# A change to a kernel

A Trainium2 kernel in Tile. Each change is traced through the code before it is run; then its result is given, and at the end why.

## The inputs

From the reference program:

~~~python
D_MODEL = 1024
BATCH = 1
SEQ = 4096
DEPTH = 1
N_MIXERS = 4
EPS = 1e-6
NEG = -1e30
BIG = 1e30
T5_BUCKETS = 32
T5_MAX_DIST = 128
ATTN_HEADS = 16
HEAD_DIM = D_MODEL // ATTN_HEADS
KV_HEADS = 4
GQA = ATTN_HEADS // KV_HEADS
Q_BLOCK = 128
SWA_WINDOW = 128
RWKV_HEAD = 64
RWKV_HEADS = D_MODEL // RWKV_HEAD
RWKV_LORA_W = 64
RWKV_LORA_A = 64
RWKV_GN_EPS = 64e-5
NSA_CMP_LEN = 32
NSA_CMP_STRIDE = 16
NSA_CMP_HIDDEN = 128
NSA_SEL_LEN = 64
NSA_TOPK = 16
NSA_WINDOW = 512
NSA_SEL_QCHUNK = 64
LRU_WIDTH = 1280
LRU_BLOCKS = 16
LRU_BLOCK = LRU_WIDTH // LRU_BLOCKS
LRU_C = 8.0
CONV_WIDTH = 4
kernel_name = "hybrid_swa_rwkv7_nsa_rglru_trunk"
~~~

The reference program's inputs, by name, type and shape:

~~~text
x: float32 [1, 4096, 1024]
t5_table: float32 [32, 16]
norm_g: float32 [1, 1024]
final_g: float32 [1024]
a_w_in: float32 [1, 1024, 2560]
a_sinks: float32 [1, 16]
a_w_out: float32 [1, 1024, 1024]
b_mu: float32 [0, 6, 1024]
b_w_in: float32 [0, 1024, 4096]
b_w0: float32 [0, 1024]
b_w1: float32 [0, 1024, 64]
b_w2: float32 [0, 64, 1024]
b_a0: float32 [0, 1024]
b_a1: float32 [0, 1024, 64]
b_a2: float32 [0, 64, 1024]
b_k_k: float32 [0, 1024]
b_k_a: float32 [0, 1024]
b_r_k: float32 [0, 16, 64]
b_lnx_w: float32 [0, 1024]
b_lnx_b: float32 [0, 1024]
b_w_out: float32 [0, 1024, 1024]
c_w_in: float32 [0, 1024, 3632]
c_cmp_pos_k: float32 [0, 32, 64]
c_cmp_k_w1: float32 [0, 2048, 128]
c_cmp_k_w2: float32 [0, 128, 64]
c_cmp_pos_v: float32 [0, 32, 64]
c_cmp_v_w1: float32 [0, 2048, 128]
c_cmp_v_w2: float32 [0, 128, 64]
c_w_out: float32 [0, 1024, 1024]
d_w_in: float32 [0, 1024, 2560]
d_conv_w: float32 [0, 4, 1280]
d_conv_b: float32 [0, 1280]
d_gate_a_w: float32 [0, 16, 80, 80]
d_gate_a_b: float32 [0, 1280]
d_gate_x_w: float32 [0, 16, 80, 80]
d_gate_x_b: float32 [0, 1280]
d_lambda: float32 [0, 1280]
d_w_out: float32 [0, 1280, 1024]
~~~

## The kernel

This version passes the check below. Parts that the changes do not touch are left out, as marked.

~~~python
import math
from contextlib import ExitStack
import numpy as np
import concourse.bass as bass
import concourse.tile as tile
from concourse import mybir
from concourse._compat import with_exitstack
F32 = mybir.dt.float32
F16 = mybir.dt.float16
I32 = mybir.dt.int32
AF = mybir.ActivationFunctionType
OP = mybir.AluOpType
AX = mybir.AxisListType
T = 4096
D = 1024
H = 16
G = 4
HD = 64
P = 128
KC = D // P
TB = 256
NTB = T // TB
WIN = 128
BUCKETS = 32
# ... lines 25 to 27 left out
SX = 2.0 ** 6
SW = 2.0 ** 6
SQ = 2.0 ** 4
SP = 2.0 ** 10
SY = 2.0 ** 2
SO = 2.0 ** 8
PROJ = SX * SW
SCORE = SQ * SQ * math.sqrt(HD)
YS = SY / (SQ * SP * 2.0 * PROJ)
def one_hot_buckets():
    exact = BUCKETS // 2
    hot = np.zeros((BUCKETS, 2 * WIN), np.float32)
    for y in range(2 * WIN):
        d = (WIN - 1 - y) % WIN
        b = d
        if d >= exact:
            b = exact + int(math.log(d / exact) / math.log(MAX_DIST / exact) * (BUCKETS - exact))
            b = min(b, BUCKETS - 1)
        hot[b, y] = 1.0
    return hot
@with_exitstack
def tile_swa_block(ctx, tc, x, xt, t5, norm_g, final_g, w_q, w_kv, w_z, sinks, w_out, hot, out):
    nc = tc.nc
    NQ, NKV = H * HD, G * HD
    const = ctx.enter_context(tc.tile_pool(name="const", bufs=1))
    work = ctx.enter_context(tc.tile_pool(name="work", bufs=1))
# ... lines 54 to 56 left out
    def open_attn():
        start.close()
        pools["attn"] = ctx.enter_context(tc.tile_pool(name="attn", bufs=1, reuse_waits="tile"))
    def atile(shape, dt, tag, bufs):
        return pools["attn"].tile(shape, dt, tag=tag, name=tag, bufs=bufs)
    psum = ctx.enter_context(tc.tile_pool(name="psum", bufs=1, space=bass.MemoryType.PSUM))
    dram = ctx.enter_context(tc.tile_pool(name="dram", bufs=1, space=bass.MemoryType.DRAM))
    def ps(tag, bufs=1, shape=(P, 512), dt=F32):
        return psum.tile(list(shape), dt, tag=tag, name=tag, bufs=bufs)
    gs = const.tile([P, KC], F32, name="gs")
    mhalf = const.tile([P, 1], F32, name="mhalf")
    nc.vector.memset(mhalf, -0.5)
    warm = const.tile([P, 1], F32, name="warm")
    nc.scalar.activation(warm, mhalf, AF.Square)
    xin, xf = {}, {}
    def load_xin(tb):
        xi = work.tile([P, 2, D], F32, tag="xin", name="xin", bufs=1)
        for t in range(2):
            xin[tb, t] = xi[:, t, :]
            r0 = tb * TB + t * P
            nc.sync.dma_start(xin[tb, t], x[r0:r0 + P, :])
    def load_xf(tb):
# ... lines 79 to 108 stand in the diff
        return st
    def factor(name, left, st):
        def blk(i, j):
# ... lines 112 to 121 stand in the diff
        return gs[:, 4 * int(name[1]) - 4 + c:4 * int(name[1]) - 3 + c] if left else SO
    def to_dram(where, c, f, scale):
        w = work.tile([P, 2, 512], F16, tag="op", name="wsp", bufs=4)
        split(w[:, 0], w[:, 1], f, scale)
        nc.scalar.dma_start(where[:, c], w)
    def plain_q(name, c, st):
# ... lines 128 to 134 stand in the diff
        nc.scalar.dma_start(wzs[name], w)
    def plain_o(c):
# ... lines 137 to 169 stand in the diff
        nc.vector.tensor_scalar(pre[:, r, r * HD:(r + 1) * HD], ij, 0.0, -BIG, op0=OP.is_lt, op1=OP.mult)
    nc.vector.tensor_scalar(gs, gs, SW, None, op0=OP.mult)
    xs = {}
    sq = {}
    def x_square(tb, t):
        sq[tb, t] = work.tile([P, 1], F32, tag="rs", name="rs", bufs=2)
        nc.scalar.activation(xin[tb, t], xin[tb, t], AF.Square, accum_out=sq[tb, t])
    def power(s, scale, eps, tag):
        ms = work.tile([P, 1], F32, tag=tag + "ms", name="ms", bufs=2)
        nc.vector.tensor_scalar(ms, s, scale, eps, op0=OP.mult, op1=OP.add)
        rr = work.tile([P, 1], F32, tag=tag + "rr", name="rr", bufs=2)
        nc.gpsimd.tensor_tensor(rr, ms, mhalf, op=OP.pow)
        return rr
    def x_factor(tb):
        for t in range(2):
            xs[tb, t] = power(sq.pop((tb, t)), 1.0 / (D * SX * SX), EPS / (SX * SX), "x")
    rows = {}
    def x_row(tb):
        p = ps("tp", 2)[:, 0:TB]
        for t in range(2):
            nc.tensor.transpose(p[:, t * P:(t + 1) * P], xs[tb, t].to_broadcast([P, P]), ident)
        rows[tb] = p
    def x_scale(tb, i):
        f = xf[tb, i]
        nc.vector.tensor_tensor(f, f, rows[tb][:, None, :].to_broadcast([P, 4, TB]), op=OP.mult)
    XB, XS = {}, {}
# ... lines 196 to 203 stand in the diff
           "t3": ((1, 1), (1, 2), (1, 1)), "t4": ((2, 1), (2, 1), (1, 2))}
    def x_sum(tb, n):
        dst, l, r = (x_blk(tb, *b) for b in SUM[n])
        nc.gpsimd.tensor_tensor(dst, l, r, op=OP.subtract)
    def x_sum_split(tb, n):
# ... lines 209 to 216 stand in the diff
            return XS[tb, name][:, kc, xi, :]
        i, t = int(name[0]) - 1, int(name[1]) - 1
# ... lines 219 to 231 stand in the diff
        return stream("z", name)
    def product_t(tb, left, right, p, place, fresh):
        for c in range(4):
            k = 0
            for kc in range(4):
                for wi, xi in PASSES:
                    nc.tensor.matmul(place(p, c), left(kc, wi)[:, c * P:(c + 1) * P], right_x(tb, right, kc, xi),
                                     start=fresh and c == 0 and k == 0, stop=c == 3 and k == 11,
                                     skip_group_check=not fresh)
                    k += 1
    def place_q(p, c):
        return p.rearrange("p (b s c i) -> p b c s i", b=2, s=2, c=2)[:, c // 2, c % 2]
    def place_z(p, c):
        return p[:, c * P:(c + 1) * P]
    def xx(tb, xi, kc):
        return XB[tb, kc // 4][:, kc % 4, xi, :]
    def proj_k(tb, gp, p):
        k = 0
        for kc in range(KC):
            for wi, xi in PASSES:
                nc.tensor.matmul(p[:, gp * TB:(gp + 1) * TB], wkv[:, kc, wi, gp * P:(gp + 1) * P], xx(tb, xi, kc),
# ... lines 253 to 255 left out
    K = const.tile([P, 2, 2, 2, P + TB], F16, name="K")
    nc.vector.memset(K[:, :, :, :, TB:], 0.0)
    def copy_m(p, scale):
        m = work.tile([P, 512], F32, tag="mc", name="mc", bufs=4)
        nc.scalar.activation(m, p, AF.Copy, scale=scale)
        return m
    def add_m(p, m):
        c = work.tile([P, 512], F32, tag="cc", name="cc", bufs=2)
        nc.vector.tensor_tensor(c, p, m, op=OP.add)
        return c
    def add_mm(a, b):
        c = work.tile([P, 512], F32, tag="cc", name="cc", bufs=2)
        nc.gpsimd.tensor_tensor(c, a, b, op=OP.add)
# ... lines 269 to 291 stand in the diff
            for wi, xi in PASSES:
                nc.tensor.matmul(p[:, t * TB:(t + 1) * TB], xx(tb, xi, kc)[:, t * P:(t + 1) * P],
                                 wkv[:, kc, wi, NKV:], start=k == 0, stop=k == 23)
                k += 1
    VF, DV = {}, {}
    DF = {}
    def evac_v(tb, p):
        v = work.tile([P, 2, 2, NKV], F16, tag="v", name="v", bufs=2)
        V[tb] = v
        pv = p.rearrange("p (t f) -> p t f", t=2)
        f = work.tile([P, 2, NKV], F32, tag="vf", name="vf", bufs=2)
# ... lines 303 to 309 stand in the diff
        if tb:
            nc.gpsimd.tensor_tensor(d[:, 0], f[:, 0], VF[tb - 1][:, 1], op=OP.subtract)
        else:
            nc.gpsimd.tensor_copy(d[:, 0], f[:, 0])
        nc.gpsimd.tensor_tensor(d[:, 1], f[:, 1], f[:, 0], op=OP.subtract)
        DF[tb] = d
    def split_dv(tb):
        d = DF.pop(tb)
# ... lines 318 to 349 stand in the diff
            for r in range(2):
                nc.vector.tensor_scalar(sink[e * HD:(e + 1) * HD, :, r, :], s4[e * HD:(e + 1) * HD, :, :, e], -1.0,
                                        None, op0=OP.mult)
    class Pair:
        def __init__(self, tb, gp, t):
            self.tb, self.gp, self.t = tb, gp, t
            self.first = tb == 0 and t == 0
            self.s, self.pt, self.pm, self.c = {}, {}, {}, None
        def scores(self, e):
            for r in range(2):
                self.half(e, r)
        def half(self, e, r):
            q = Q[self.tb, self.gp, self.t]
            s = ps("s", 2, (P, 2, 256))
            for hp in range(2):
                lhs = q[:, e, (2 * hp + r) * P:(2 * hp + r + 1) * P]
                for hl in range(2):
                    k = K[:, e, hl, self.gp]
                    if r == 0:
                        rhs = k[:, self.t * P:self.t * P + 3 * HD]
                    else:
                        a = k[:, self.t * P + 3 * HD:self.t * P + 4 * HD]
                        rhs = bass.AP(tensor=a.tensor, offset=a.offset, ap=[a.ap[0], [-HD, 3], [1, HD]])
                    nc.tensor.matmul(s[:, hp, 0:3 * HD], lhs, rhs, start=hl == 0, stop=hl == 1)
            self.s[e, r] = s
        def post(self, e):
            g = 2 * self.gp + e
            if not self.c:
                self.c = atile([P, 8, P + 1], F32, "c", 2)
                self.m = work.tile([P, 8], F32, tag="m", name="m", bufs=3)
                self.l = work.tile([P, 8], F32, tag="l", name="l", bufs=3)
                sk = sink[:, 2 * self.gp:2 * self.gp + 2].rearrange("p g r c -> p (g r c)")
                nc.gpsimd.tensor_copy(self.c[:, :, P], sk)
            for r in range(2):
                s = self.s.pop((e, r))
                dst, src = s[:, :, 0:HD], s[:, :, 2 * HD:3 * HD]
                if r:
                    dst, src = src, dst
                nc.vector.copy_predicated(dst, sel[:, None, :].to_broadcast([P, 2, HD]), src)
                for hp in range(2):
                    u = 4 * e + 2 * r + hp
                    b = bias[:, 2 * g + hp, (1 - r) * HD:(1 - r) * HD + P]
                    sv = s[:, hp, r * HD:r * HD + P]
                    cu = self.c[:, u, :P]
                    if self.first:
                        nc.vector.tensor_tensor(cu, sv, b, op=OP.add)
                        sv, b = cu, pre[:, r, :]
                    nc.vector.tensor_tensor_reduce(out=cu, in0=sv, in1=b, scale=-1.0 / SCORE,
                                                   scalar=sink[:, g, r, hp:hp + 1], op0=OP.add, op1=OP.min,
                                                   accum_out=self.m[:, u:u + 1])
        def exps(self, e):
            for u in range(4 * e, 4 * e + 4):
                cu = self.c[:, u, :]
                nc.scalar.activation(cu, cu, AF.Exp, bias=self.m[:, u:u + 1], scale=-1.0,
                                     accum_out=self.l[:, u:u + 1])
# ... lines 405 to 416 stand in the diff
            for u in range(4):
# ... lines 418 to 430 stand in the diff
            if self.first:
                todo = [(self.pm, V[tb], 0)]
            else:
                todo = [(self.pt, V[tb] if t else V[tb - 1], 1 - t), (self.pm, DV[tb], t)]
            n = 3 * len(todo)
            k = 0
            for w, v, vt in todo:
                for vi, pi in PASSES:
                    for e in range(2):
                        g = 2 * self.gp + e
                        nc.tensor.matmul(o[e * HD:(e + 1) * HD, :], v[:, vt, vi, g * HD:(g + 1) * HD], w[e][:, pi],
                                         start=k == 0, stop=k == n - 1)
                    k += 1
            self.o = o
        def gate(self):
            y = atile([P, 512], F32, f"y{self.gp}{self.t}", 1)
            nc.vector.scalar_tensor_tensor(y, self.o, YS, Z[self.tb, self.gp, self.t], op0=OP.mult, op1=OP.mult)
            Y[self.tb, self.t, self.gp] = y
    Y = {}
    R = {}
    def load_r(tb):
        r = atile([P, 2, D], F32, "r", 1)
        for t in range(2):
            R[tb, t] = r[:, t, :]
            r0 = tb * TB + t * P
            nc.sync.dma_start(R[tb, t], x[r0:r0 + P, :])
    YO = {}
    YSUM = {"s1": ((1, 0), (1, 0), (1, 1), OP.add), "s2": ((1, 0), (1, 0), (0, 0), OP.subtract),
            "s4": ((0, 1), (0, 1), (1, 0), OP.subtract), "s3": ((1, 0), (1, 1), (1, 0), OP.subtract)}
    def sum_y(tb, name):
        dst, l, r, op = YSUM[name]
        nc.gpsimd.tensor_tensor(Y[(tb, *dst)], Y[(tb, *l)], Y[(tb, *r)], op=op)
# ... lines 463 to 470 stand in the diff
            for wi, yi in PASSES:
                nc.tensor.matmul(p, YO[left][:, yi, c * P:(c + 1) * P], right(c, wi), start=fresh and k == 0,
                                 stop=k == 11, skip_group_check=not fresh)
                k += 1
    def res(tb, t, eh):
        return R[tb, t][:, eh * 512:(eh + 1) * 512]
    CS = 1.0 / (SY * SO)
    def add_p(tb, t, eh, p):
        r = res(tb, t, eh)
        nc.vector.scalar_tensor_tensor(r, p, CS, r, op0=OP.mult, op1=OP.add)
    def add_c(tb, t, eh, m):
        r = res(tb, t, eh)
        nc.gpsimd.tensor_tensor(r, r, m, op=OP.add)
    def out_square(tb, t):
        junk = work.tile([P, D], F16, tag="op", name="junk", bufs=4)
        sq["o", tb, t] = work.tile([P, 1], F32, tag="ss", name="ss", bufs=2)
        nc.scalar.activation(junk, R[tb, t], AF.Square, accum_out=sq["o", tb, t])
    def out_factor(tb, t):
        R[tb, t, "rr"] = power(sq.pop(("o", tb, t)), 1.0 / D, EPS, "o")
    def out_store(tb, t):
        r = R[tb, t]
        nc.vector.scalar_tensor_tensor(r, r, R[tb, t, "rr"], gf, op0=OP.mult, op1=OP.mult)
        r0 = tb * TB + t * P
# ... lines 494 to 503 stand in the diff
        return banks[key]
# ... lines 505 to 519 stand in the diff
        def copy(name):
            return lambda p: keep.update({name: copy_m(p, 1.0)})
        def add(name, m):
            return lambda p: keep.update({name: add_m(p, keep[m])})
# ... lines 524 to 533 stand in the diff
                if k == 1:
                    bank((key, b), names[b])
# ... lines 536 to 542 stand in the diff
              lambda gp, t, p: done(tb, gp, t, p))
    STEADY = {
        "q": (0, 1, 3, 5, 6, 4, 9), "k": (7, 8), "v": (10, 12), "z": (11, 13, 14, 15, 17, 16, 20),
        "o": (43, 44, 46, 48, 49, 47, 52),
        "qplain": (0, 1, 2, 3, 4, 5, 6, 6), "zplain": (11, 13, 14, 15, 16, 17, 20, 20),
        "oplain": (43, 44, 46, 47, 48, 49, 50, 50),
        "qp22": 9, "qs11": 7, "qs12": 6, "qs22": 15, "vd": 14, "dv": 18,
        "zp22": 20, "zs11": 18, "zs12": 29, "zs22": 26,
        "op": (50, 48, 49, 55), "on": (52, 56), "om": (54, 58), "os": (58, 61), "res": 40,
        "ysum": {"s1": 41, "s2": 43, "s4": 44, "s3": 46},
        "ysplit": {"11": 40, "s1": 42, "12": 41, "s2": 44, "s4": 45, "s3": 47, "22": 49},
        "yplain": {"11": 40, "12": 41, "21": 44, "22": 45},
        "pairs": {(0, 0): (10, 11, 14, 20, 22, 12, 13, 17, 18, 20, 25, 27),
                  (1, 0): (16, 17, 21, 22, 27, 18, 21, 23, 24, 26, 29, 31),
                  (0, 1): (22, 23, 25, 26, 33, 24, 25, 28, 29, 32, 36, 38),
                  (1, 1): (26, 28, 30, 35, 37, 29, 30, 33, 35, 37, 39, 40)},
        "xload": 5, "xq": (11, 11), "xm": 12, "xr": 13, "xscale": (14, 14), "xsplit": (16, 19),
        "xsum": {"t1": 17, "t2": 22, "t3": 26, "t4": 27},
        "xsumsplit": {"t1": 19, "t2": 24, "t3": 29, "t4": 28},
    }
    SHORT = (0, 1, 2, 3, 5, 2, 3, 4, 5, 7, 8, 9)
# ... lines 564 to 575 stand in the diff
        plan = {0: FIRST, NTB - 2: NEXT_TO_LAST, NTB - 1: LAST}.get(tb, STEADY)
        def there(v):
# ... lines 578 to 596 stand in the diff
                if tb:
                    at("load", s, load_s, "z", b, wzs[b])
            plain_t(slots, tb, "z", "abca" if tb == 0 else "baba", left_z, place_z, done_z)
        else:
            for n, s in enumerate(S["z"]):
                at("load", s - 4, load_s, "z", LEFT[n], wzs[LEFT[n]])
            chain_t(S, tb, "z", "bac", left_z, place_z, done_z)
        for (gp, t), (sc0, po0, ex0, no0, tu0, sc1, po1, ex1, no1, tu1, va, ga) in S["pairs"].items():
            pr = Pair(tb, gp, t)
            for e, (sc, po, ex, no, tu) in enumerate(((sc0, po0, ex0, no0, tu0), (sc1, po1, ex1, no1, tu1))):
# ... lines 607 to 614 stand in the diff
            slots = S["oplain"]
# ... lines 616 to 622 stand in the diff
                  lambda t, eh, p: add_p(tb, t, eh, p))
        else:
            for n, s in enumerate(S["o"]):
                at("load", s - 4, load_s, "o", RIGHT[n], wos[RIGHT[n]])
# ... lines 627 to 647 stand in the diff
            for t in range(2):
                at("soft", S["xq"][t], x_square, tb + 1, t)
# ... lines 650 to 695 stand in the diff
                for f in work_of[s][n]:
                    f()
    emit(range(STATIC))
    with tc.manual_schedule(engines={mybir.EngineType.PE, mybir.EngineType.Activation, mybir.EngineType.DVE,
                                     mybir.EngineType.Pool}):
        emit(range(STATIC, total))
def kernel(**inputs):
    import concourse.bacc as bacc
    from concourse.bass_utils import run_bass_kernel_spmd
    nc = bacc.Bacc("TRN2", target_bir_lowering=False, num_devices=1, dynamic_dma_scratch_size=1024)
    arrays, args = {}, []
    def give(name, a):
        a = np.ascontiguousarray(a)
        arrays[name] = a
        args.append(nc.dram_tensor(name, a.shape, mybir.dt.from_np(a.dtype), kind="ExternalInput").ap())
    def rows(a):
        return np.asarray(a, np.float32)
    x = rows(inputs["x"]).reshape(T, D)
    w = rows(inputs["a_w_in"]).reshape(D, -1)
    nq, nkv = H * HD, G * HD
    def heads(a):
        return a.reshape(D, 2, 2, H // G, HD).transpose(0, 1, 3, 2, 4).reshape(D, nq)
    give("in_x", x)
    give("in_xt", x.reshape(NTB, TB, KC, P).transpose(0, 3, 2, 1))
# ... lines 720 to 724 left out
    give("in_a_sinks", rows(inputs["a_sinks"]).reshape(H))
    give("in_wo", rows(inputs["a_w_out"]).reshape(2, 2, H // G, HD, D).transpose(0, 2, 1, 3, 4).reshape(nq, D))
    give("in_hot", one_hot_buckets())
    args.append(nc.dram_tensor("out_0", (T, D), F32, kind="ExternalOutput").ap())
# ... lines 729 to 731 left out
    return np.asarray(r.results[0]["out_0"]).reshape(1, T, D)
~~~

## The check

Each version is built for the chip and then run in the instruction-level simulator with its race detector on. The run must end, and the outputs must be finite and agree with the reference within bounds. A version can fail by a data race, a semaphore race, a deadlock, NaN or inf, wrong values, a read of memory that it has not written, or a refusal by the build. The simulator fills memory that was never written with NaN and refuses most reads of bytes that still belong to an earlier tile. Tile gives a tile its slot at its first write; tiles of one tag take their slots in the order in which the code first writes them, while other ready work may be reordered; a deadlock over slots is found when the kernel is built. The race detector takes semaphore waits and drains, with what follows from them, as order. Queue order serves between TensorE's matmuls and transposes, except in the row-tile case below; on another engine it does not order a compute instruction's write after an earlier compute instruction's read, whatever the distance. It also counts as data races, when nothing orders them, two engines on one PSUM bank and 32-partition quadrant, reads included; two matmuls from different row tiles of one tiling mode into one bank and quadrant; and two Pool instructions in which different Q7 cores both read or both write the same 16 partitions, the cores being counted from each operand's start partition. A wait on an engine's compute instruction covers its earlier compute instructions. Most reads of SBUF or PSUM bytes last written under another tensor's name are refused, padding included.

## Change 1, to the kernel above

~~~diff
--- before.py
+++ after.py
@@ -79,30 +79,39 @@
         for i in range(2):
             xf[tb, i] = work.tile([P, 4, TB], F32, tag="xf", name="xf", bufs=2)
             nc.sync.dma_start(xf[tb, i], xt[tb, :, 4 * i:4 * i + 4, :])
+    EARLY = 8
+    def load_kv(kc):
+        st = work.tile([P, 512], F32, tag=("q00", "q01", "q10", "q11", "z00", "z01", "z10", "z11")[kc], name="wst",
+                       bufs=1)
+        nc.sync.dma_start(st, w_kv[kc * P:(kc + 1) * P, :])
+        return st
+    kv = [load_kv(kc) for kc in range(EARLY)]
     load_xin(0)
+    th = const.tile([BUCKETS, H], F32, name="th")
+    nc.sync.dma_start(th, t5)
+    hb = work.tile([BUCKETS, 2 * WIN], F32, tag="mc", name="hb", bufs=4)
+    nc.sync.dma_start(hb, hot)
     load_xf(0)
     nc.scalar.dma_start(gs, norm_g.rearrange("(c p) -> p c", p=P))
+    s1 = const.tile([P, H], F32, name="s1")
+    nc.scalar.dma_start(s1, bass.AP(tensor=sinks.tensor, offset=sinks.offset, ap=[[0, P], [1, H]]))
     ORDER = (("11", "X"), ("s1", "Z"), ("s2", "X"), ("12", "W"), ("s3", "X"), ("s4", "Z"), ("22", "X"))
     LEFT = ("11", "s1", "s2", "12", "s3", "s4", "22")
     RIGHT = ("11", "t1", "t2", "21", "t3", "22", "t4")
-    PLAIN = {"q": 2, "z": 3, "o": 3}
+    PLAIN = {"q": 2, "z": 2, "o": 2}
     BLOCKS = ("11", "12", "21", "22")
-    NRES = 6
-    STATIC = 105
+    STATIC = 30
+    SUMS = 12
+    FIFTH = 5
     HOME = {"11": 0, "21": 1, "22": 2, "12": 3}
-    wq = [const.tile([P, 4, 2, 512], F16, name=f"wq{n}") for n in range(NRES)]
+    wq = [const.tile([P, 4, 2, 512], F16, name=f"wq{n}") for n in range(4)]
     wkv = const.tile([P, KC, 2, 512], F16, name="wkv")
-    wqs = {n: dram.tile([P, 4, 2, 512], F16, name=f"wqs{n}") for n in range(NRES, 7)}
+    wqs = {n: dram.tile([P, 4, 2, 512], F16, name=f"wqs{n}") for n in range(4, 7)}
     wzs = {n: dram.tile([P, 4, 2, 512], F16, name=f"wzs{n}") for n in set(LEFT) | set(BLOCKS)}
     wos = {n: dram.tile([P, 4, 2, 512], F16, name=f"wos{n}") for n in set(RIGHT) | set(BLOCKS)}
     def split(hi, lo, f, scale):
         nc.scalar.activation(hi, f, AF.Copy, scale=scale)
         nc.vector.scalar_tensor_tensor(lo, f, scale, hi, op0=OP.mult, op1=OP.subtract)
-    def load_kv(kc):
-        st = work.tile([P, 512], F32, tag=("q00", "q01", "q10", "q11", "z00", "z01", "z10", "z11")[kc], name="wst",
-                       bufs=1)
-        nc.sync.dma_start(st, w_kv[kc * P:(kc + 1) * P, :])
-        return st
     def load_pair(w, c, st):
         for j in range(2):
             nc.sync.dma_start(st[:, j, :], w[(4 * j + c) * P:(4 * j + c + 1) * P, :])
@@ -112,10 +121,10 @@
             return st[:, j - 1, (i - 1) * 512:i * 512] if left else st[:, i - 1, (j - 1) * 512:j * 512]
         if name[0] not in "st":
             return blk(int(name[0]), int(name[1]))
-        dst, l, r, op = {"s1": ((2, 1), (2, 1), (2, 2), OP.add), "s2": ((2, 1), (2, 1), (1, 1), OP.subtract),
-                         "s3": ((1, 1), (2, 2), (2, 1), OP.subtract), "s4": ((1, 2), (1, 2), (2, 1), OP.subtract),
-                         "t1": ((1, 2), (1, 2), (1, 1), OP.subtract), "t2": ((1, 2), (2, 2), (1, 2), OP.subtract),
-                         "t3": ((1, 1), (1, 2), (1, 1), OP.subtract), "t4": ((2, 1), (2, 1), (1, 2), OP.subtract)}[name]
+        dst, l, r, op = {"s1": ((2, 1), (2, 1), (2, 2), OP.add), "s2": ((1, 1), (2, 1), (1, 1), OP.subtract),
+                         "s3": ((2, 2), (2, 2), (1, 1), OP.subtract), "s4": ((1, 2), (1, 2), (1, 1), OP.subtract),
+                         "t1": ((1, 2), (1, 2), (1, 1), OP.subtract), "t2": ((2, 2), (2, 2), (1, 2), OP.subtract),
+                         "t3": ((1, 1), (2, 2), (1, 1), OP.subtract), "t4": ((2, 1), (2, 1), (2, 2), OP.subtract)}[name]
         nc.gpsimd.tensor_tensor(blk(*dst), blk(*l), blk(*r), op=op)
         return blk(*dst)
     def g_of(name, left, c):
@@ -128,7 +137,7 @@
         w = wq[HOME[name]]
         split(w[:, c, 0], w[:, c, 1], factor(name, True, st), g_of(name, True, c))
     def plain_z(name, raw):
-        w = work.tile([P, 4, 2, 512], F16, tag="ws", name="ws", bufs=3)
+        w = work.tile([P, 4, 2, 512], F16, tag="ws", name="ws", bufs=4)
         for c in range(4):
             split(w[:, c, 0], w[:, c, 1], factor(name, True, raw[c]), g_of(name, True, c))
         WS["z", name] = w
@@ -137,33 +146,46 @@
         st = load_pair(w_out, c, atile([P, 2, D], F32, "r", 1))
         for name in BLOCKS:
             to_dram(wos[name], c, factor(name, False, st), SO)
-    def sums(w, c, left, to):
-        st = work.tile([P, 2, D], F32, tag="xin", name="wst", bufs=1)
-        load_pair(w, c, st)
+    def sums(s, w, c, left, to):
+        keep = []
+        def load():
+            keep.append(load_pair(w, c, work.tile([P, 2, D], F32, tag="stage", name="wst", bufs=1)))
+        def scale(j):
+            nc.scalar.activation(keep[0][:, j, :], keep[0][:, j, :], AF.Copy, scale=gs[:, 4 * j + c:4 * j + c + 1])
+        at("load", s, load)
         if left:
             for j in range(2):
-                nc.scalar.activation(st[:, j, :], st[:, j, :], AF.Copy, scale=gs[:, 4 * j + c:4 * j + c + 1])
-        for n, name in enumerate(LEFT if left else RIGHT):
-            if name[0] in "st":
-                to(n, name, c, factor(name, left, st))
-    def sum_q(n, name, c, f):
-        split(wq[n][:, c, 0], wq[n][:, c, 1], f, 1.0)
-    def sum_z(n, name, c, f):
-        to_dram(wzs[name], c, f, 1.0)
-    def sum_o(n, name, c, f):
-        to_dram(wos[name], c, f, SO)
-    ji = const.tile([P, P], I32, name="ji")
+                at("high", s + 3, scale, j)
+        for i, (n, name) in enumerate((n, name) for n, name in enumerate(LEFT if left else RIGHT) if name[0] in "st"):
+            at("sum", s + 4 + i // 2, lambda name=name: keep.append(factor(name, left, keep[0])))
+            at_split(s + 5 + i // 2, lambda n=n, name=name, i=i: to(s + 5 + i // 2, n, name, c, keep[1 + i]))
+    def sum_to(s, where, c, f, scale):
+        w = work.tile([P, 2, 512], F16, tag="wsp", name="wsp", bufs=2)
+        nc.scalar.activation(w[:, 0], f, AF.Copy, scale=scale)
+        at("soft", s + 1, lambda: nc.scalar.dma_start(where[:, c], w))
+        return lambda: nc.vector.scalar_tensor_tensor(w[:, 1], f, scale, w[:, 0], op0=OP.mult, op1=OP.subtract)
+    def sum_q(s, n, name, c, f):
+        if n >= 4:
+            return sum_to(s, wqs[n], c, f, 1.0)
+        w = wq[n]
+        nc.scalar.activation(w[:, c, 0], f, AF.Copy)
+        return lambda: nc.vector.tensor_tensor(w[:, c, 1], f, w[:, c, 0], op=OP.subtract)
+    def sum_z(s, n, name, c, f):
+        return sum_to(s, wzs[name], c, f, 1.0)
+    def sum_o(s, n, name, c, f):
+        return sum_to(s, wos[name], c, f, SO)
+    ji = work.tile([P, 512], I32, tag="mc", name="ji", bufs=4)[:, :P]
     nc.gpsimd.iota(ji, pattern=[[1, P]], base=0, channel_multiplier=-1)
     ident = const.tile([P, P], F32, name="ident")
     nc.vector.tensor_scalar(ident, ji, 0.0, None, op0=OP.is_equal)
     own_m = const.tile([P, P], F16, name="own_m")
     nc.vector.tensor_scalar(own_m, ji, 0.0, None, op0=OP.is_ge)
-    ij = const.tile([P, HD], I32, name="ij")
+    ij = work.tile([P, 512], I32, tag="mc", name="ij", bufs=4)[:, :HD]
     for a in range(2):
         nc.gpsimd.iota(ij[a * HD:(a + 1) * HD], pattern=[[-1, HD]], base=0, channel_multiplier=1)
     sel = const.tile([P, HD], I32, name="sel")
     nc.vector.tensor_scalar(sel, ij, 0.0, None, op0=OP.is_ge)
-    pre = const.tile([P, 2, P], F32, name="pre")
+    pre = work.tile([P, 4, P], F32, tag="xt4", name="pre", bufs=1)
     nc.vector.memset(pre[:, 0, HD:], -BIG)
     nc.vector.memset(pre[:, 1, :HD], 0.0)
     for r in range(2):
@@ -196,8 +218,8 @@
     def x_split(tb, i):
         d = work.tile([P, 4, 2, TB], F16, tag=f"xb{i}", name="xb", bufs=1)
         nc.scalar.activation(d[:, :, 0, :], xf[tb, i], AF.Copy)
-        nc.vector.tensor_tensor(d[:, :, 1, :], xf[tb, i], d[:, :, 0, :], op=OP.subtract)
         XB[tb, i] = d
+        return lambda: nc.vector.tensor_tensor(d[:, :, 1, :], xf[tb, i], d[:, :, 0, :], op=OP.subtract)
     def x_blk(tb, i, j):
         return xf[tb, i - 1][:, :, (j - 1) * P:j * P]
     SUM = {"t1": ((1, 2), (1, 2), (1, 1)), "t2": ((1, 2), (2, 2), (1, 2)),
@@ -209,8 +231,8 @@
         s = x_blk(tb, *SUM[n][0])
         d = work.tile([P, 4, 2, P], F16, tag=f"x{n}", name="xs", bufs=1)
         nc.scalar.activation(d[:, :, 0, :], s, AF.Copy)
-        nc.vector.tensor_tensor(d[:, :, 1, :], s, d[:, :, 0, :], op=OP.subtract)
         XS[tb, n] = d
+        return lambda: nc.vector.tensor_tensor(d[:, :, 1, :], s, d[:, :, 0, :], op=OP.subtract)
     PASSES = ((0, 0), (0, 1), (1, 0))
     def right_x(tb, name, kc, xi):
         if name[0] == "t":
@@ -219,13 +241,17 @@
         return XB[tb, i][:, kc, xi, t * P:(t + 1) * P]
     WS = {}
     def load_s(key, name, src):
-        WS[key, name] = work.tile([P, 4, 2, 512], F16, tag="ws", name="ws", bufs=3)
+        WS[key, name] = work.tile([P, 4, 2, 512], F16, tag="ws", name="ws", bufs=4)
         nc.sync.dma_start(WS[key, name], src)
     def stream(key, name):
         return lambda kc, wi: WS[key, name][:, kc, wi, :]
     def left_q(name):
         n = LEFT.index(name)
-        return (lambda kc, wi: wq[n][:, kc, wi, :]) if n < NRES else stream("q", name)
+        return (lambda kc, wi: wq[n][:, kc, wi, :]) if n < len(wq) else stream("q", name)
+    def load_fifth():
+        w = work.tile([P, 4, 2, 512], F16, tag="stage", name="wq4", bufs=1)
+        nc.sync.dma_start(w, wqs[4])
+        wq.append(w)
     def left_q_plain(name):
         return lambda kc, wi: wq[HOME[name]][:, kc, wi, :]
     def left_z(name):
@@ -269,23 +295,31 @@
         return c
     def done_q(tb, gp, t, f):
         q = work.tile([P, 2, 512], F16, tag=f"q{gp}{t}", name="q", bufs=1)
+        half = [slice(e * HD, (e + 1) * HD) for e in range(2)]
         for e in range(2):
-            own, other = slice(e * HD, (e + 1) * HD), slice((1 - e) * HD, (2 - e) * HD)
-            nc.scalar.activation(q[own, e], f[own], AF.Copy, scale=SQ / PROJ)
-            nc.vector.scalar_tensor_tensor(q[other, e], f[own], SQ / PROJ, q[own, e], op0=OP.mult, op1=OP.subtract)
+            nc.scalar.activation(q[half[e], e], f[half[e]], AF.Copy, scale=SQ / PROJ)
         Q[tb, gp, t] = q
+        def low():
+            for e in range(2):
+                nc.vector.scalar_tensor_tensor(q[half[1 - e], e], f[half[e]], SQ / PROJ, q[half[e], e], op0=OP.mult,
+                                               op1=OP.subtract)
+        return low
+    def shift_k(tb):
+        nc.vector.tensor_copy(K[:, :, :, :, 0:P], K[:, :, :, :, TB:])
     def evac_k(tb, p):
-        nc.vector.tensor_copy(K[:, :, :, :, 0:P], K[:, :, :, :, TB:])
         pv = p.rearrange("p (g t) -> p g t", g=2)
         half = [slice(e * HD, (e + 1) * HD) for e in range(2)]
         for e in range(2):
-            hi, lo = (K[half[e], e, hl, :, P:] for hl in range(2))
-            nc.scalar.activation(hi, pv[half[e]], AF.Copy, scale=SQ / PROJ)
-            nc.vector.scalar_tensor_tensor(lo, pv[half[e]], SQ / PROJ, hi, op0=OP.mult, op1=OP.subtract)
+            nc.scalar.activation(K[half[e], e, 0, :, P:], pv[half[e]], AF.Copy, scale=SQ / PROJ)
         for e in range(2):
-            other = half[1 - e]
-            nc.scalar.activation(K[other, e, 0, :, P:], pv[half[e]], AF.Copy, scale=SQ / PROJ)
-            nc.vector.tensor_copy(K[other, e, 1, :, P:], K[half[e], e, 1, :, P:])
+            nc.vector.scalar_tensor_tensor(K[half[e], e, 1, :, P:], pv[half[e]], SQ / PROJ, K[half[e], e, 0, :, P:],
+                                           op0=OP.mult, op1=OP.subtract)
+        for e in range(2):
+            nc.scalar.activation(K[half[1 - e], e, 0, :, P:], K[half[e], e, 0, :, P:], AF.Copy)
+        def low():
+            for e in range(2):
+                nc.vector.tensor_copy(K[half[1 - e], e, 1, :, P:], K[half[e], e, 1, :, P:])
+        return low
     def proj_v(tb, t, p):
         k = 0
         for kc in range(KC):
@@ -303,7 +337,7 @@
         VF[tb] = f
         nc.scalar.activation(f, pv, AF.Copy, scale=SQ / PROJ)
         nc.scalar.activation(v[:, :, 0, :], pv, AF.Copy, scale=SQ / PROJ)
-        nc.vector.scalar_tensor_tensor(v[:, :, 1, :], pv, SQ / PROJ, v[:, :, 0, :], op0=OP.mult, op1=OP.subtract)
+        return lambda: nc.vector.tensor_tensor(v[:, :, 1, :], f, v[:, :, 0, :], op=OP.subtract)
     def diff_v(tb):
         f = VF[tb]
         d = work.tile([P, 2, NKV], F32, tag="mc", name="df", bufs=4)
@@ -318,32 +352,26 @@
         dv = work.tile([P, 2, 2, NKV], F16, tag="dv", name="dv", bufs=2)
         DV[tb] = dv
         nc.scalar.activation(dv[:, :, 0, :], d, AF.Copy)
-        nc.vector.tensor_tensor(dv[:, :, 1, :], d, dv[:, :, 0, :], op=OP.subtract)
+        return lambda: nc.vector.tensor_tensor(dv[:, :, 1, :], d, dv[:, :, 0, :], op=OP.subtract)
     def done_z(tb, gp, t, f):
         z = work.tile([P, 512], F32, tag=f"z{gp}{t}", name="z", bufs=1)
         nc.scalar.activation(z, f, AF.Tanh, scale=0.5 / PROJ)
-        nc.vector.scalar_tensor_tensor(z, z, 1.0, f, op0=OP.add, op1=OP.mult)
         Z[tb, gp, t] = z
+        return lambda: nc.vector.scalar_tensor_tensor(z, z, 1.0, f, op0=OP.add, op1=OP.mult)
     bias = const.tile([P, H // 2, HD + P], F32, name="bias")
     sink = const.tile([P, G, 2, 2], F32, name="sink")
     gf = const.tile([P, D], F32, name="gf")
     def make_bias():
-        th = const.tile([BUCKETS, H], F32, name="th")
-        nc.sync.dma_start(th, t5)
-        hb = work.tile([BUCKETS, 2 * WIN], F32, tag="mc", name="hb", bufs=4)
-        nc.sync.dma_start(hb, hot)
-        s1 = const.tile([P, H], F32, name="s1")
-        nc.sync.dma_start(s1, bass.AP(tensor=sinks.tensor, offset=sinks.offset, ap=[[0, P], [1, H]]))
         pe = ps("tp", 2)
         nc.tensor.matmul(pe[:H, :2 * WIN], th, hb, start=True, stop=True)
         row = work.tile([H, 2 * WIN], F32, tag="cc", name="row", bufs=2)
         nc.vector.tensor_scalar(row, pe[:H, :2 * WIN], SCORE, None, op0=OP.mult)
-        scr = dram.tile([H, HD, 2 * WIN], F32, name="scr")
-        nc.sync.dma_start(scr, row[:, None, :].to_broadcast([H, HD, 2 * WIN]))
+        scr = dram.tile([H, 2 * WIN], F32, name="scr")
+        nc.scalar.dma_start(scr, row)
         for e in range(2):
-            src = bass.AP(tensor=scr.tensor, offset=scr.offset + e * HD * 2 * WIN + HD - 1,
-                          ap=[[2 * WIN - 1, HD], [2 * HD * 2 * WIN, H // 2], [1, HD + P]])
-            nc.sync.dma_start(bias[e * HD:(e + 1) * HD], src)
+            src = bass.AP(tensor=scr.tensor, offset=scr.offset + e * 2 * WIN + HD - 1,
+                          ap=[[-1, HD], [2 * 2 * WIN, H // 2], [1, HD + P]])
+            nc.scalar.dma_start(bias[e * HD:(e + 1) * HD], src)
         nc.sync.dma_start(gf, bass.AP(tensor=final_g.tensor, offset=final_g.offset, ap=[[0, P], [1, D]]))
         s4 = s1.rearrange("p (g c e) -> p g c e", g=G, c=2)
         for e in range(2):
@@ -405,12 +433,13 @@
         def normalise(self, e):
             rl = work.tile([P, 4], F32, tag="rl", name="rl", bufs=3)
             nc.vector.reciprocal(rl, self.l[:, 4 * e:4 * e + 4])
-            for u in range(4):
-                cu = self.c[:, 4 * e + u, :P]
-                if u % 2:
-                    nc.scalar.activation(cu, cu, AF.Copy, scale=rl[:, u:u + 1])
-                else:
-                    nc.vector.tensor_scalar(cu, cu, rl[:, u:u + 1], None, op0=OP.mult)
+            cu = [self.c[:, 4 * e + u, :P] for u in range(4)]
+            for u in (0, 2):
+                nc.vector.tensor_scalar(cu[u], cu[u], rl[:, u:u + 1], None, op0=OP.mult)
+            def odd():
+                for u in (1, 3):
+                    nc.scalar.activation(cu[u], cu[u], AF.Copy, scale=rl[:, u:u + 1])
+            return odd
         def turn(self, e):
             p = ps("tp", 2)
             pv = p.rearrange("p (h q) -> p h q", h=4)
@@ -418,13 +447,15 @@
                 r, hp = divmod(u, 2)
                 nc.tensor.transpose(pv[:, 2 * hp:2 * hp + 2, r * HD:(r + 1) * HD], self.c[:, 4 * e + u, :P], ident)
             w = atile([P, 2, 512], F16, f"pt{e}", 1)
+            m = atile([P, 2, 512], F16, f"pm{e}", 1)
+            self.pt[e], self.pm[e] = w, m
             nc.scalar.activation(w[:, 0], p, AF.Copy, scale=SP)
-            nc.vector.scalar_tensor_tensor(w[:, 1], p, SP, w[:, 0], op0=OP.mult, op1=OP.subtract)
-            self.pt[e] = w
-            self.pm[e] = atile([P, 2, 512], F16, f"pm{e}", 1)
-            nc.vector.tensor_tensor(self.pm[e].rearrange("p l (h q) -> p (l h) q", h=4),
-                                    w.rearrange("p l (h q) -> p (l h) q", h=4),
-                                    own_m[:, None, :].to_broadcast([P, 8, P]), op=OP.mult)
+            def low():
+                nc.vector.scalar_tensor_tensor(w[:, 1], p, SP, w[:, 0], op0=OP.mult, op1=OP.subtract)
+                nc.vector.tensor_tensor(m.rearrange("p l (h q) -> p (l h) q", h=4),
+                                        w.rearrange("p l (h q) -> p (l h) q", h=4),
+                                        own_m[:, None, :].to_broadcast([P, 8, P]), op=OP.mult)
+            return low
         def values(self):
             o = ps("o")
             tb, t = self.tb, self.t
@@ -463,8 +494,9 @@
     def split_y(tb, name):
         s = Y[(tb, *YSUM[name][0])] if name in YSUM else Y[tb, int(name[0]) - 1, int(name[1]) - 1]
         YO[name] = work.tile([P, 2, 512], F16, tag="op", name="yo", bufs=4)
-        nc.scalar.activation(YO[name][:, 0], s, AF.Copy)
-        nc.vector.tensor_tensor(YO[name][:, 1], s, YO[name][:, 0], op=OP.subtract)
+        yo = YO[name]
+        nc.scalar.activation(yo[:, 0], s, AF.Copy)
+        return lambda: nc.vector.tensor_tensor(yo[:, 1], s, yo[:, 0], op=OP.subtract)
     def product_o(left, right, p, fresh):
         k = 0
         for c in range(4):
@@ -494,10 +526,16 @@
         nc.sync.dma_start(out[r0:r0 + P, :], r)
     SLOTS = 25
     total = SLOTS * (NTB + 1) + 30
-    PHASES = ("bank", "attn", "sum", "split", "soft", "load", "main", "scores")
+    PHASES = ("bank", "attn", "sum", "norm", "turn", "high", "move", "low", "soft", "load", "main", "scores")
     work_of = [{n: [] for n in PHASES} for _ in range(total)]
     def at(phase, s, f, *a):
         work_of[s][phase].append(lambda: f(*a))
+    def at_two(first, second, s, f, *a):
+        rest = []
+        at(first, s, lambda: rest.append(f(*a)))
+        at(second, s, lambda: rest[0]())
+    def at_split(s, f, *a):
+        at_two("high", "low", s, f, *a)
     banks = {}
     def bank(key, name):
         banks[key] = ps(f"p{name}")
@@ -505,15 +543,20 @@
     def filler(slots, key, name, f, evac):
         at("main", slots[0], lambda: f(0, bank(key, name)))
         at("main", slots[1], lambda: f(1, banks[key]))
-        at("bank", slots[1] + 1, lambda: evac(banks[key]))
-    def chain(slots, key, names, f, steps):
+        at_two("bank", "low", slots[1] + 1, lambda: evac(banks[key]))
+    def chain(slots, key, names, f, steps, last_low):
         def go(n):
             b = "XZW".index(ORDER[n][1])
             p = bank((key, b), names[b]) if n in (0, 1, 3) else banks[key, b]
             f(n, p)
         for n, s in enumerate(slots):
             at("main", s, go, n)
-            at("bank", s + 1, lambda n=n: steps[n](banks[key, "XZW".index(ORDER[n][1])]))
+            def empty(n=n):
+                return steps[n](banks[key, "XZW".index(ORDER[n][1])])
+            if n == 6 and last_low:
+                at_two("bank", "low", s + 1, empty)
+            else:
+                at("bank", s + 1, empty)
     def chain_t(S, tb, key, names, left, place, done):
         keep = {}
         k = key
@@ -524,10 +567,10 @@
         steps = [copy("m1"), copy("m5"), copy("u2"), add("11", "m1"), copy("u3"), add("12", "u2"),
                  lambda p: done(tb, 1, 0, p)]
         chain(S[k], (key, tb), names,
-              lambda n, p: product_t(tb, left(LEFT[n]), RIGHT[n], p, place, n in (0, 1, 3)), steps)
+              lambda n, p: product_t(tb, left(LEFT[n]), RIGHT[n], p, place, n in (0, 1, 3)), steps, True)
         at("sum", S[k + "p22"], lambda: keep.update({"22": add_mm(keep["u3"], keep["m5"])}))
         for gp, t in ((0, 0), (0, 1), (1, 1)):
-            at("split", S[f"{k}s{gp + 1}{t + 1}"], lambda gp=gp, t=t: done(tb, gp, t, keep[f"{gp + 1}{t + 1}"]))
+            at_split(S[f"{k}s{gp + 1}{t + 1}"], lambda gp=gp, t=t: done(tb, gp, t, keep[f"{gp + 1}{t + 1}"]))
     def plain(slots, key, names, f, done):
         for b, (i, j) in enumerate(((1, 1), (1, 2), (2, 1), (2, 2))):
             def go(k, b=b, i=i, j=j):
@@ -536,7 +579,9 @@
                 f(i, j, k, banks[key, b], k == 1)
             for k in (1, 2):
                 at("main", slots[2 * b + k - 1], go, k)
-            at("bank", slots[2 * b + 1] + 1, lambda b=b, i=i, j=j: done(i - 1, j - 1, banks[key, b]))
+            def empty(b=b, i=i, j=j):
+                return done(i - 1, j - 1, banks[key, b]) or (lambda: None)
+            at_two("bank", "low", slots[2 * b + 1] + 1, empty)
     def plain_t(slots, tb, key, names, left, place, done):
         plain(slots, (key, tb), names,
               lambda i, j, k, p, fresh: product_t(tb, left(f"{i}{k}"), f"{k}{j}", p, place, fresh),
@@ -564,12 +609,14 @@
     def moved(pairs, by):
         return {p: tuple(s + d for s in v) for (p, v), d in zip(pairs.items(), by)}
     FIRST = dict(STEADY, k=(0, 1), v=(2, 3), qplain=(4, 5, 6, 7, 8, 9, 10, 10), vd=5, dv=6,
-                 zplain=(11, 12, 13, 14, 15, 16, 17, 17), xload=8, pairs=moved(STEADY["pairs"], (7, 5, 4, 2)))
+                 zplain=(11, 12, 13, 14, 15, 16, 17, 17), xload=8, pairs=moved(STEADY["pairs"], (2, 2, 2, 1)))
     LAST = dict(STEADY, vd=13, dv=15, zs12=18, zp22=19, zs22=20,
                 pairs={p: tuple(s + d for d in SHORT) for p, s in zip(STEADY["pairs"], (11, 14, 17, 20))},
                 o=(31, 32, 33, 35, 36, 34, 37), op=(34, 35, 35, 37), on=(37, 38), om=(38, 39), os=(38, 39), res=32,
                 ysum={"s1": 30, "s2": 31, "s4": 32, "s3": 33},
                 ysplit={"11": 29, "s1": 30, "12": 31, "s2": 31, "s4": 32, "s3": 34, "22": 34})
+    PLAIN_X = dict(xsplit=(21, 22), xsum={"t1": 22, "t2": 24, "t3": 26, "t4": 27},
+                   xsumsplit={"t1": 23, "t2": 25, "t3": 29, "t4": 28})
     NEXT_TO_LAST = dict(STEADY, op=(49, 48, 47, 51), on=(50, 54), om=(51, 55), os=(52, 56))
     def block(tb):
         s0 = SLOTS * tb
@@ -578,19 +625,22 @@
             if isinstance(v, dict):
                 return {k: there(a) for k, a in v.items()}
             return tuple(s0 + s for s in v) if isinstance(v, tuple) else s0 + v
+        isplain = {n: tb < m for n, m in PLAIN.items()}
+        if isplain["z"]:
+            plan = dict(plan, **PLAIN_X)
         S = {k: there(v) for k, v in plan.items()}
-        isplain = {n: tb < m for n, m in PLAIN.items()}
         if isplain["q"]:
             plain_t(S["qplain"], tb, "q", "cabc" if tb == 0 else "abca", left_q_plain, place_q, done_q)
         else:
-            for n in range(NRES, 7):
+            for n in range(4 if tb < FIFTH else 5, 7):
                 at("load", S["q"][n] - 4, load_s, "q", LEFT[n], wqs[n])
             chain_t(S, tb, "q", "abc", left_q, place_q, done_q)
+        at("attn", S["k"][1], shift_k, tb)
         filler(S["k"], ("k", tb), "a" if tb == 0 else "b", lambda a, p: proj_k(tb, a, p),
                lambda p: evac_k(tb, p))
         filler(S["v"], ("v", tb), "b" if tb == 0 else "c", lambda a, p: proj_v(tb, a, p), lambda p: evac_v(tb, p))
         at("sum", S["vd"], diff_v, tb)
-        at("split", S["dv"], split_dv, tb)
+        at_split(S["dv"], split_dv, tb)
         if isplain["z"]:
             slots = S["zplain"]
             for b, s in zip(BLOCKS, (slots[0] - 4, slots[0] - 3, slots[4] - 4, slots[5] - 4)):
@@ -607,8 +657,8 @@
                 at("scores", sc, pr.scores, e)
                 at("attn", po, pr.post, e)
                 at("soft", ex, pr.exps, e)
-                at("soft", no, pr.normalise, e)
-                at("attn", tu, pr.turn, e)
+                at_two("norm", "soft", no, pr.normalise, e)
+                at_two("turn", "low", tu, pr.turn, e)
             at("attn", va, pr.values)
             at("attn", ga, pr.gate)
         if isplain["o"]:
@@ -616,7 +666,7 @@
             for n, (b, s) in enumerate(zip(("11", "21", "12", "22") * 2, slots)):
                 at("load", s - 4, load_s, ("o", n), b, wos[b])
             for b, s in S["yplain"].items():
-                at("split", s, split_y, tb, b)
+                at_split(s, split_y, tb, b)
             plain(slots, ("o", tb), "cbac" if tb + 1 < PLAIN["z"] else "cabc",
                   lambda i, j, k, p, fresh: product_o(f"{i}{k}", stream(("o", 4 * i + 2 * j + k - 7), f"{k}{j}"), p,
                                                       fresh),
@@ -627,21 +677,21 @@
             for n, s in S["ysum"].items():
                 at("sum", s, sum_y, tb, n)
             for n, s in S["ysplit"].items():
-                at("split", s, split_y, tb, n)
+                at_split(s, split_y, tb, n)
             keep = {}
             def copy(name):
                 return lambda p: keep.update({name: copy_m(p, CS)})
             steps = [copy(0), copy(1), copy(2), lambda p: add_p(tb, 0, 0, p), copy(3), lambda p: add_p(tb, 0, 1, p),
                      lambda p: add_p(tb, 1, 0, p)]
             chain(S["o"], ("o", tb), "cab", lambda n, p: product_o(LEFT[n], stream("o", RIGHT[n]), p, n in (0, 1, 3)),
-                  steps)
+                  steps, False)
             for i, (t, eh) in enumerate(((0, 0), (1, 1), (0, 1), (1, 1))):
                 at("sum", S["op"][i], lambda i=i, t=t, eh=eh: add_c(tb, t, eh, keep[i]))
         at("load", S["res"], load_r, tb)
         for t in range(2):
             at("soft", S["on"][t], out_square, tb, t)
             at("attn", S["om"][t], out_factor, tb, t)
-            at("split", S["os"][t], out_store, tb, t)
+            at("move", S["os"][t], out_store, tb, t)
         if tb + 1 < NTB:
             at("load", S["xload"], load_xin, tb + 1)
             at("load", S["xload"], load_xf, tb + 1)
@@ -650,46 +700,47 @@
             at("attn", S["xm"], x_factor, tb + 1)
             at("attn", S["xr"], x_row, tb + 1)
             for i in range(2):
-                at("split", S["xscale"][i], x_scale, tb + 1, i)
-                at("split", S["xsplit"][i], x_split, tb + 1, i)
+                at("move", S["xscale"][i], x_scale, tb + 1, i)
+                at_split(S["xsplit"][i], x_split, tb + 1, i)
             if tb + 1 >= min(PLAIN["q"], PLAIN["z"]):
                 for n in SUM:
                     at("sum", S["xsum"][n], x_sum, tb + 1, n)
-                    at("split", S["xsumsplit"][n], x_sum_split, tb + 1, n)
+                    at_split(S["xsumsplit"][n], x_sum_split, tb + 1, n)
     for tb in range(NTB):
         block(tb)
+    make_bias()
     for t in range(2):
         x_square(0, t)
     x_factor(0)
     x_row(0)
     for i in range(2):
         x_scale(0, i)
-    kv = [load_kv(kc) for kc in range(KC)]
+    kv += [load_kv(kc) for kc in range(EARLY, KC)]
     raw = {}
     for c in range(4):
-        st = (work.tile([P, 2, D], F32, tag="ws", name="wst", bufs=3) if c < 3 else
+        st = (work.tile([P, 2, D], F32, tag="ws", name="wst", bufs=4) if c < 3 else
               ramp.tile([P, 2, D], F32, tag="raw3", name="wst", bufs=1))
         raw["q", c] = load_pair(w_q, c, st)
     for c in range(3):
         raw["z", c] = load_pair(w_z, c, ramp.tile([P, 2, D], F32, tag=f"raw{c}", name="wst", bufs=1))
     for i in range(2):
-        x_split(0, i)
         for kc in range(4 * i, 4 * i + 4):
             split(wkv[:, kc, 0], wkv[:, kc, 1], kv[kc], gs[:, kc:kc + 1])
+        x_split(0, i)()
     for name in BLOCKS:
         for c in range(4):
             plain_q(name, c, raw["q", c])
     raw["z", 3] = load_pair(w_z, 3, ramp.tile([P, 2, D], F32, tag="raw3", name="wst", bufs=1))
     for n, name in enumerate(BLOCKS):
-        at("split", (6, 7, 9, 11)[n], lambda name=name: plain_z(name, [raw["z", c] for c in range(4)]))
-    at("load", 8, make_bias)
-    work_of[18]["bank"].insert(0, open_attn)
+        at("move", (6, 7, 9, 11)[n], lambda name=name: plain_z(name, [raw["z", c] for c in range(4)]))
+    work_of[12]["bank"].insert(0, open_attn)
     at("load", 12, lambda: nc.sync.dma_start(wqs[6], wq[HOME["22"]]))
     for c in range(4):
-        at("split", (18, 22, 25, 28)[c], plain_o, c)
-        at("soft", SLOTS + (13, 17, 21, 25)[c], sums, w_q, c, True, sum_q)
-        at("soft", 2 * SLOTS + (13, 17, 21, 25)[c], sums, w_z, c, True, sum_z)
-        at("soft", 3 * SLOTS + (13, 17, 21, 25)[c], sums, w_out, c, False, sum_o)
+        at("move", (18, 22, 25, 28)[c], plain_o, c)
+        sums(SUMS + 6 * c, w_q, c, True, sum_q)
+        sums(SUMS + 24 + 6 * c, w_z, c, True, sum_z)
+        sums(SUMS + 48 + 6 * c, w_out, c, False, sum_o)
+    at("load", SLOTS * FIFTH - 10, load_fifth)
     def emit(slots):
         for s in slots:
             for n in PHASES:
~~~

### Trace

1. The diff, hunk by hunk.
- Prologue: `load_kv` moves up, and `th`, `hb` and `s1` load early. `PLAIN` becomes 2, 2, 2. `STATIC` is 30, `SUMS` 12, `FIFTH` 5. `wq` shrinks to four tiles, with `wqs` 4 to 6 in DRAM.
- `factor`: new destination blocks. `plain_z` and `load_s`: tag "ws" has 4 bufs.
- `sums`: spread over slots, using tags "stage" (1 buf) and "wsp" (2 bufs). `ji`/`ij` move to "mc", `pre` to "xt4".
- `x_split`, `x_sum_split`, `done_q`, `evac_k`, `evac_v`, `split_dv`, `done_z`, `normalise`, `turn`, `split_y`: the second half is returned as a closure. `shift_k` is new.
- `make_bias`: `scr` loses its HD copies, and the read steps by -1.
- Scheduler: new `PHASES`, `at_two`, `at_split`. FIRST pairs come earlier, `PLAIN_X` is new, `open_attn` moves to slot 12, `load_fifth` goes to slot 115.

2. Do the new in-place sums still give the same values? `s1`: block 21 becomes a21+a22. `s2`: block 11 becomes s1-a11. `s3`: block 22 becomes a22-s2 = a11-a21. `s4`: block 12 becomes a12-s2. The old `s3` was a22 minus s2 held in 21, which is the same. For the right side, t1 is in 12, t2 = b22-t1 in 22, t3 = t2-b11 = b22-b12 in 11, and t4 = b21-t2 in 21. All four agree with the old lines, and no sum's block is overwritten by a later sum.

3. Is the bias read in range? The element is `HD - 1 - p + j` in a row of 256, with p to 63 and j to 191. That runs from 0 to 254. The old step `2 * WIN - 1` over identical rows gave the same element. The rearrangement holds.

4. Does `shift_k` move K too early? For a steady block it runs in "attn" at relative slot 8. The previous block's last scores, (1,1) at 29, are relative slot 4, and FIRST's moved ones are 5. At tb 0 it runs at slot 1 and copies zeros from `nc.vector.memset(K[:, :, :, :, TB:], 0.0)`, before `evac_k` in slot 2. `pre` in "xt4" is last used by tb 0 posts, in slot 23; the first `x_sum_split` of t4 is in slot 25 + 28 = 53. Both close.

5. Where do the sums fall? `sums(SUMS + 6 * c, w_q, ...)` gives s = 12, 18, 24, 30. For z, s = 36, 42, 48, 54; for o, 60, 66, 72, 78. Each loads at s, scales at s+3, forms i = 0, 1 in "sum" of s+4 and i = 2, 3 in s+5. It splits i = 0, 1 in "high"/"low" of s+5 and i = 2, 3 in s+6. The last read of "stage" (s+6, low) precedes the next load (s+6, load), so one buffer serves. `load_fifth` at 115 comes after 84. No trouble with "stage".

6. Does "wsp" rotate? `sum_to` allocates `work.tile([P, 2, 512], F16, tag="wsp", name="wsp", bufs=2)`. It writes the tile at once by `nc.scalar.activation(w[:, 0], ...)`, and appends `at("soft", s + 1, lambda: nc.scalar.dma_start(where[:, c], w))`.
 Q chunks: i = 0, 1 are n = 1, 2, which go to `wq` and take no "wsp". Only n = 4, 5 (s3, s4) take one each, in slot s+6, stored in soft of s+7. The next pair comes six slots later, so the q case closes.
 Z chunk c = 0, s = 36: all four names go through `sum_to`. Slot 41, "high": s1 takes buffer 0 and s2 buffer 1. Their stores go to slot 42, "soft". Slot 42, "high": s3 needs a third "wsp" tile, so one of the two buffers must be released. Its release needs the store of s1 finished.

7. Which comes first on ScalarE in slot 42? `PHASES` is "bank", "attn", "sum", "norm", "turn", "high", "move", "low", "soft", and so on. The s3 activation is in "high", and the s1 store is in "soft" of the same slot, on the same engine's queue, by `nc.scalar.dma_start`. The closures are emitted in that order by `for n in PHASES`. Slot 42 lies past `STATIC = 30`, inside `tc.manual_schedule(engines={... Activation ...})`, which fixes the engine's order as written.
 So the ScalarE activation for s3 waits for a slot that only a later ScalarE instruction can free. In that fixed order the later store cannot be issued past the blocked activation. Could another buffer help? `bufs=2`, and both are held by s1 and s2. Could the store be hoisted? Before slot 30 other ready work may be reordered; here the list keeps it in place. This is a cycle over slots, found at build. Every z chunk and every o chunk repeats it.

8. Other places, briefly. tb 1 is plain for q, since 1 < 2. Its products for blocks (2,1) and (2,2) run in slots 29 to 31 and read `wq[HOME["21"]]` and `wq[HOME["22"]]`, which are `wq[1]` and `wq[2]`. `sum_q` overwrites those same tiles with s1 and s2: chunk 0 in slot 17, chunk 1 in 23, chunk 2 in "high"/"low" of 29, before main. Three of four chunks are the wrong matrix, so values would be wrong if the run got that far.

9. Are `wzs` sums ready for tb 2? It streams z; the load of s1 is at 50 + 13 - 4 = 59. Chunk c = 3 has s = 54 and splits s1 in 59, and its store is in soft of 60. The load of slot 59 therefore reads `wzs["s1"][:, 3]` before any write, which is a never-written read in the run. s2 loads in 60 after its store in soft of 60, and is fine.

10. "ws" with 4 bufs: from tb 2 each load comes four slots before its use, for q, z and plain o alike, so the order of first writes matches the order of use. No cycle is seen there. The lines that would total SBUF are partly left out, so no space sum is formed.

11. Weighing: the slot cycle of step 7 is met when the kernel is built, before the never-written DRAM read of step 9 and the wrong `wq` values of step 8 can show in a run. The one doubt is whether the DMA issue on ScalarE is held in the manual order; it is an Activation instruction, and that set names Activation. The forecast is a deadlock, with a never-written read as the next fault behind it and wrong values after that.

Verdict before the run: it deadlocks (chance of passing: 3 in 100).

### Result

The version deadlocked.

~~~text
DeadlockException: Deadlock detected!
Tile xf_3476 (needed by I-3477, InstDMACopy from kernel.py::81) is waiting for a slot of tag 'xf' (without tag= or offset=, a tile's tag is its name) of pool 'work' (bufs=2); all of that tag's slots are held by xf_1901, xf_1903.
Tile r_4128 (needed by I-4129, InstDMACopy from kernel.py::487) is waiting for a slot of tag 'r' (without tag= or offset=, a tile's tag is its name) of pool 'attn' (bufs=1); all of that tag's slots are held by r_2545.
Tile wst_2695 (needed by I-2696, InstDMACopy from kernel.py::117) is waiting for a slot of tag 'stage' of pool 'work' (bufs=1); all of that tag's slots are held by wst_2263.
Tile xin_5006 (needed by I-5007, InstDMACopy from kernel.py::77) is waiting for a slot of tag 'xin' (without tag= or offset=, a tile's tag is its name) of pool 'work' (bufs=1); all of that tag's slots are held by xin_3473.
Tile wsp_2681 (needed by I-2682, InstActivation from kernel.py::164) is waiting for a slot of tag 'wsp' (without tag= or offset=, a tile's tag is its name) of pool 'work' (bufs=2); all of that tag's slots are held by wsp_2604, wsp_2606.
Tile ws_2788 (needed by I-2789, InstDMACopy from kernel.py::245) is waiting for a slot of tag 'ws' (without tag= or offset=, a tile's tag is its name) of pool 'work' (bufs=4); all of that tag's slots are held by ws_2325, ws_2408, ws_2693, ws_2760.
If the tiles on a line above must be live at the same time, raise bufs= for their tag or give some of them another tag.
  line 780, in kernel: with tile.TileContext(nc, schedule_with_timeline_sim=True) as tc:
~~~

## Trying a fix

Step 7 found it: wsp_2681, needed by I-2682 (InstActivation, line 164), waits on wsp_2604 and wsp_2606 in 'wsp' (bufs=2). Storing in the split's own slot cures that and step 9. Step 8's overwrite is mended by parking s1 and s2 in DRAM until slot 36.

~~~diff
--- before.py
+++ after.py
@@ -107,5 +107,5 @@
     wq = [const.tile([P, 4, 2, 512], F16, name=f"wq{n}") for n in range(4)]
     wkv = const.tile([P, KC, 2, 512], F16, name="wkv")
-    wqs = {n: dram.tile([P, 4, 2, 512], F16, name=f"wqs{n}") for n in range(4, 7)}
+    wqs = {n: dram.tile([P, 4, 2, 512], F16, name=f"wqs{n}") for n in (1, 2, 4, 5, 6)}
     wzs = {n: dram.tile([P, 4, 2, 512], F16, name=f"wzs{n}") for n in set(LEFT) | set(BLOCKS)}
     wos = {n: dram.tile([P, 4, 2, 512], F16, name=f"wos{n}") for n in set(RIGHT) | set(BLOCKS)}
@@ -163,12 +163,8 @@
         w = work.tile([P, 2, 512], F16, tag="wsp", name="wsp", bufs=2)
         nc.scalar.activation(w[:, 0], f, AF.Copy, scale=scale)
-        at("soft", s + 1, lambda: nc.scalar.dma_start(where[:, c], w))
+        at("soft", s, lambda: nc.scalar.dma_start(where[:, c], w))
         return lambda: nc.vector.scalar_tensor_tensor(w[:, 1], f, scale, w[:, 0], op0=OP.mult, op1=OP.subtract)
     def sum_q(s, n, name, c, f):
-        if n >= 4:
-            return sum_to(s, wqs[n], c, f, 1.0)
-        w = wq[n]
-        nc.scalar.activation(w[:, c, 0], f, AF.Copy)
-        return lambda: nc.vector.tensor_tensor(w[:, c, 1], f, w[:, c, 0], op=OP.subtract)
+        return sum_to(s, wqs[n], c, f, 1.0)
     def sum_z(s, n, name, c, f):
         return sum_to(s, wzs[name], c, f, 1.0)
@@ -741,4 +737,6 @@
         sums(SUMS + 24 + 6 * c, w_z, c, True, sum_z)
         sums(SUMS + 48 + 6 * c, w_out, c, False, sum_o)
+    for n in (1, 2):
+        at("load", SUMS + 24, nc.sync.dma_start, wq[n], wqs[n])
     at("load", SLOTS * FIFTH - 10, load_fifth)
     def emit(slots):
~~~

Each slot takes two 'wsp' tiles and stores both in its "soft" phase, before the next slot's "high" needs them. The z store of slot 59 now precedes the load of slot 59. The last q store of s1 and s2 is in slot 35; the reload at 36 follows the plain reads of slot 31 and precedes slot 51. No SBUF is added. The remaining risk is another slot cycle or race in later blocks under the new phases, which the first fault hid. Chance of passing: 77 in 100.

The patched version was refused by the build.

~~~text
ValueError: I-158: neuron-cc cannot compile the DMA traced at kernel.py:370. Its source access pattern on scr_156 is [[-1, 64], [512, 8], [1, 192]] ([step, count] in elements, after Bass reshaped it to match the other side), starting at element 63. Dim 0 has a step of -1, and only a later dim may step backwards through DRAM. Issue one DMA for each step of dim 0, or copy in forward order and reorder afterwards (a matmul with a flipped identity reverses the partitions of finite values).
  line 780, in kernel: r = run_bass_kernel_spmd(nc, [arrays], core_ids=[0])
~~~

### A second try, on top of the first

The first try's cause holds: the slot deadlock is gone, and the build now refuses another line of change 1 that it hid. I-158, the DMA at line 370 in `make_bias`, reads scr_156 by [[-1, 64], [512, 8], [1, 192]] from element 63. The change gave `scr` one row of 256 per head, so partition p must start at 63 - p, and dim 0, the partitions, steps by -1. Only a later dim may step backwards through DRAM. The repair can give dim 0 a forward step with the same elements. HD equal copies of each row do: a step of 2 * WIN - 1 = 255 goes one row on and one element back, reaching 256p + 63 - p + j. The single-row layout is itself the fault, so those lines return; the early loads and the scalar queue stay. The other printed backward steps, in `Pair.half` and `iota`, touch no DRAM.

~~~diff
--- before.py
+++ after.py
@@ -363,9 +363,9 @@
         row = work.tile([H, 2 * WIN], F32, tag="cc", name="row", bufs=2)
         nc.vector.tensor_scalar(row, pe[:H, :2 * WIN], SCORE, None, op0=OP.mult)
-        scr = dram.tile([H, 2 * WIN], F32, name="scr")
-        nc.scalar.dma_start(scr, row)
+        scr = dram.tile([H, HD, 2 * WIN], F32, name="scr")
+        nc.scalar.dma_start(scr, row[:, None, :].to_broadcast([H, HD, 2 * WIN]))
         for e in range(2):
-            src = bass.AP(tensor=scr.tensor, offset=scr.offset + e * 2 * WIN + HD - 1,
-                          ap=[[-1, HD], [2 * 2 * WIN, H // 2], [1, HD + P]])
+            src = bass.AP(tensor=scr.tensor, offset=scr.offset + e * HD * 2 * WIN + HD - 1,
+                          ap=[[2 * WIN - 1, HD], [2 * HD * 2 * WIN, H // 2], [1, HD + P]])
             nc.scalar.dma_start(bias[e * HD:(e + 1) * HD], src)
         nc.sync.dma_start(gf, bass.AP(tensor=final_g.tensor, offset=final_g.offset, ap=[[0, P], [1, D]]))
~~~

Both access patterns are those of the kernel that passed, only issued from the scalar queue, so dim 0 steps forward by 255 and the last element read in a row of 256 is 254 - 63 = 191 at p = 63 and 254 at p = 0. The DRAM tile grows 64-fold; SBUF does not change. The slots already close, since the build came past them. What remains is a race or wrong values in the simulator, which no run has reached yet. Chance of passing: 80 in 100.

The patched version passed the check.

The run confirms all edits of both tries together; the patched version was not run on a chip. No run tested the DRAM detour for s1 and s2 alone, nor the move that closes step 9. The patch cures the slot cycle for the check. It gives up the direct writes into `wq[1]` and `wq[2]`, the slot between a split and its store, and the single-row `scr`. The second try calls the single-row layout "itself the fault". That is too strong: what the build refused is the backward step in dim 0, and its message allows one DMA for each step of dim 0, which would keep the single row. No further place to mend shows.

## Why change 1 failed

A tile's slot is released by its last use. On an engine whose order is fixed, that use must therefore be written before that engine's own first write that waits for the slot. The code and the first message give this rule. Before the change, `to_dram` wrote each store straight after its split, and `STATIC = 105` kept all the sums out of the manual order.

The second fault has its own rule, given by the build's refusal: a DMA's access pattern may not step backwards through DRAM in dim 0, only in a later dim. The `HD` copies of each row in `scr` had kept that step forward.

On a chip. The build stops while the instructions are being ordered, so no program exists and nothing reaches a chip.

The trace in hindsight. Step 7 decided it, on the counts of step 6, and the result settles step 11's doubt over the fixed Activation order.

Two steps have a false detail that leaves the verdict alone. Step 5 has each chunk scale at s+3, but `scale` is placed only under `if left:`, so the o chunks take no scale; the slots it counts stay the same. Step 10 says "from tb 2 each load comes four slots before its use, for q, z and plain o". With `PLAIN` o at 2, plain o serves tb 0 and 1 only; its lead is still four slots.

Step 3 checked the elements of the bias read, which are right, but not whether the build accepts a backward dim 0, so its "The rearrangement holds" is false. So step 11 named the wrong next fault: behind the deadlock came the refusal of that DMA, before any never-written read could show.

Steps 8 and 9 recount correctly but were not run. The patched version has neither fault: `wq[1]` and `wq[2]` are loaded in slot 36, after the last plain read in 31, and the last z store of s1 comes in "soft" of slot 59, ahead of that slot's "load".

To carry over. When a change defers a tile's last use to a later slot on an engine with a hand-fixed order, count the tiles of its tag that the engine first writes before that use is emitted, and compare with `bufs`. Check the phase order within the slot as well as the slot number. For a rewritten DMA pattern over DRAM, check the sign of the step in dim 0 as well as the elements it reaches.
